# A change to a kernel

A Trainium2 kernel in raw Bass. Each change is traced through the code before it is run; then its result is given, and at the end why.

## The inputs

From the reference program:

~~~python
D_MODEL = 1024
BATCH = 1
SEQ = 256
DEPTH = 2
CHUNK = 64
Q_BLOCK = 128
LN_EPS = 1e-5
DEEPNORM_ALPHA = (2 * DEPTH) ** 0.25
DEEPNORM_BETA = (8 * DEPTH) ** -0.25
D_FF = 2816
FFN_RES = 0.5
H_A = 8
HD_A = 64
ROT_A = HD_A // 4
ROPE_THETA = 500000.0
A_W = H_A * 2 * HD_A
H_B = 16
P_B = 64
D_INNER = H_B * P_B
G_B = 2
N_B = 128
CONV_B = 4
CONV_DIM = D_INNER + 2 * G_B * N_B
H_C = 16
HD_C = 64
C_W = H_C * HD_C
N_BRANCH = 3
BR_W = 1024
_SEGMENTS = (A_W, A_W, A_W, D_INNER, CONV_DIM, H_B, C_W, C_W, C_W, N_BRANCH * D_MODEL)
SPLIT_POINTS = tuple(int(v) for v in np.cumsum(_SEGMENTS)[:-1])
N_IN = int(sum(_SEGMENTS))
DEPTH_2 = 1
D_MIX = D_MODEL
HEAD_DIM = 64
GDN_HEADS = (D_MIX // 2) // HEAD_DIM
GDN_WIDTH = GDN_HEADS * HEAD_DIM
CONV_K = 4
SWA_Q_HEADS = (D_MIX // 2) // HEAD_DIM
SWA_KV_HEADS = 2
SWA_GROUP = SWA_Q_HEADS // SWA_KV_HEADS
SWA_Q_WIDTH = SWA_Q_HEADS * HEAD_DIM
SWA_KV_WIDTH = SWA_KV_HEADS * HEAD_DIM
WINDOW = 128
BLOCK = 128
N_GROUPS = 4
def setup_inputs(seed=0):
    out = dict(first_inputs(seed))
    for name, value in second_inputs(seed + 1).items():
        if name != "x":
            out[name + "_2"] = value
    return out
def setup_inputs(seed=0):
    import zlib
    import numpy as np
    out = dict(_drawn_inputs(seed))
    spreads = {}
    factors = {'gate_bias': 8.0,
     'diff_lambda': 3.077,
     'diff_subln_g': 8.0,
     'ssm_conv_b': 7.289,
     'ssm_D': 8.0,
     'ssm_norm_g': 8.0,
     'b_ada_2': 4.749,
     'gdn_out_norm_2': 3.968,
     'q_norm_2': 8.0,
     'k_norm_2': 8.0,
     'sinks_2': 64.0,
     'b_group_2': 24.557,
     'b_router_2': 27.769}
    for name, (base, spread) in spreads.items():
        noise = np.random.default_rng([zlib.crc32(name.encode()), seed]).standard_normal(out[name].shape)
        drawn = base * np.exp(spread * noise) if base else spread * noise
        out[name] = jnp.asarray(drawn.astype(out[name].dtype))
    for name, factor in factors.items():
        out[name] = (out[name] * factor).astype(out[name].dtype)
    return out
~~~

## The kernel

This version passes the check below. Parts that the changes do not touch are left out, as marked.

~~~python
from contextlib import ExitStack
import numpy as np
import concourse.bass as bass
from concourse import mybir
F32 = mybir.dt.float32
F32R = mybir.dt.float32r
I32 = mybir.dt.int32
ACT = mybir.ActivationFunctionType
ALU = mybir.AluOpType
AX = mybir.AxisListType
P = 128
TT = 2
TOK = P * TT
D = 1024
KT = D // P
# ... lines 16 to 22 left out
RMS_EPS = 1e-6
# ... lines 24 to 35 left out
EXPERTS, GROUPS, PER_GROUP = 32, 4, 8
ROUTE = GROUPS + EXPERTS
W2 = dict(qkv=0, z=3 * G2W, ab=4 * G2W, sq=4 * G2W + 2 * H2, skv=5 * G2W + 2 * H2)
LEVELS = 6
TILES = TT + GROUPS - 1
SLOTS = TILES * P
ADA_COLS = 6 * D // (2 * LAYERS)
NS, NH = 12, 6
CHUNK_COLS = 1024
R_XBC, R_GATES, R_QKC, R_MT, R_BRT, ROOM = 2048, 5192, 6984, 7240, 13128, 17224
R_SPARE = ROOM - D
R_PERM, R_SLOTS, R_WSLOT, R_H, R_ROUTE, R_PERM_T, R_PLAN = 6144, 7424, 8064, 8192, 10240, 10624, 11904
# ... lines 48 to 63 left out
    half, c = P // 2, np.arange(P // 2)[None, :]
# ... lines 65 to 67 left out
    half = ROT_A // 2
# ... lines 69 to 83 left out
    at, cols = 0, []
# ... lines 85 to 91 left out
N_CONSTS = CONSTS["slots"][0]
def build(nc, A, out, stop=99):
# ... lines 94 to 100 left out
    def sem(name):
        return ctx.enter_context(nc.semaphore(name))
    consts = sb("consts", [P, -(-N_CONSTS // 8) * 8])
# ... lines 104 to 108 left out
    merged = sb("merged", [P, TT, D])
    hidden = sb("hidden", [P, TT * D])
    small = sb("small", [P, 256])
    gate_row = sb("gate_row", [P, D])
    vecs = sb("vecs", [P, 1536])
    room = sb("room", [P, ROOM])
    ps = ctx.enter_context(nc.psum_tensor("ps", [P, 8, 512], F32))
    def const(name, rows=P):
        at, n = CONSTS[name]
        return consts[0:rows, at:at + n]
    ident = const("ident")
    def view(t, at, *dims):
        n = int(np.prod(dims))
        names = " ".join(f"d{i}" for i in range(len(dims)))
        return t[:, at:at + n].rearrange(f"p ({names}) -> p {names}", **{f"d{i}": d for i, d in enumerate(dims)})
# ... lines 124 to 128 left out
    tok_hi, tok_lo = over("tok_hi", [P, TT, D], "hidden"), over("tok_lo", [P, TT, D], "merged")
    perm = over("perm", [P, TT, SLOTS], "room", R_PERM)
# ... lines 131 to 140 left out
    def bc(ap, shape):
        return ap.to_broadcast(shape) if not isinstance(shape, int) else ap.to_broadcast([shape])
    def view_bank(b, *dims):
        names = " ".join(f"d{i}" for i in range(len(dims)))
        n = int(np.prod(dims))
        return ps[:, b, 0:n].rearrange(f"p ({names}) -> p {names}", **{f"d{i}": d for i, d in enumerate(dims)})
    full = [sem(f"full{s}") for s in range(NS)]
    rounded, split, used = sem("rounded"), sem("split"), sem("used")
    evac_act, evac_dve = sem("evac_act"), sem("evac_dve")
    pow_asked, pow_done = sem("pow_asked"), sem("pow_done")
    feat_turned, feat_rounded, feat_split = sem("to_features"), sem("feat_rounded"), sem("feat_split")
# ... lines 152 to 154 left out
        chunks = halves = evac_act = evac_dve = turns = powers = sums = 0
        pair = 1
        released = {0: (), 1: ()}
    plan = Counted()
    stream = []
    class Chunk:
        def __init__(self, pieces, cols=CHUNK_COLS):
# ... lines 162 to 189 left out
    def tick_dve(dve, c, i=None):
        if c.n + NH < len(stream):
            split_chunk(dve, stream[c.n + NH], i)
# ... lines 193 to 226 left out
        def __init__(self, src, dst):
            self.src, self.dst = src, dst
            self.number = plan.turns
            plan.turns += 1
        def value(self, kp):
            return 4 * self.number + kp + 1
# ... lines 233 to 241 left out
        def act(self, act, kp, bank):
            act.wait_ge(feat_turned, self.value(kp))
            nc.scalar.copy(self.dst[0][:, 2 * kp:2 * kp + 2, :], view_bank(bank, 2, TOK)).then_inc(feat_rounded, 1)
        def dve(self, dve, kp, bank):
            dve.wait_ge(feat_rounded, self.value(kp))
            k = slice(2 * kp, 2 * kp + 2)
            nc.vector.tensor_tensor(self.dst[1][:, k, :], view_bank(bank, 2, TOK), self.dst[0][:, k, :], ALU.subtract).then_inc(feat_split, 1)
    class TileTurn:
        def __init__(self):
            self.number = plan.turns
            plan.turns += 1
        def value(self, n):
            return 4 * self.number + n + 1
# ... lines 255 to 257 left out
        def bank(self, t, half):
            return 2 * t + half
        def parts(self, t, half):
            return [part[:, 4 * half:4 * half + 4, t * P:(t + 1) * P] for part in xT]
        def pe(self, pe, t, half):
            for kk in range(4):
                k = 4 * half + kk
                ins = pe.transpose(ps[:, self.bank(t, half), kk * P:(kk + 1) * P], x[:, t, k * P:(k + 1) * P], ident)
            ins.then_inc(feat_turned, 1)
        def act(self, act, t, half):
            act.wait_ge(feat_turned, self.value(2 * t + half))
            nc.scalar.copy(self.parts(t, half)[0], view_bank(self.bank(t, half), 4, P)).then_inc(feat_rounded, 1)
        def dve(self, dve, t, half):
            dve.wait_ge(feat_rounded, self.value(2 * t + half))
            hi_part, lo_part = self.parts(t, half)
            nc.vector.tensor_tensor(lo_part, view_bank(self.bank(t, half), 4, P), hi_part, ALU.subtract).then_inc(feat_split, 1)
    class TurnPair:
        def __init__(self, turn, half):
            self.turn, self.half = turn, half
            self.pair = plan.pair
            self.released = plan.released[self.pair]
            plan.released[self.pair] = ((feat_split, turn.value(2 * half + 1)),)
# ... lines 280 to 285 left out
        def act(self, act):
            for j in range(2):
                self.turn.act(act, 2 * self.half + j, 4 + 2 * self.pair + j)
        def dve(self, dve):
            for j in range(2):
                self.turn.dve(dve, 2 * self.half + j, 4 + 2 * self.pair + j)
    class Dense:
        def __init__(self, kind, w, col, n, stat, dst=None, gate=None, banks=None, evacs=(1, 1)):
# ... lines 294 to 317 left out
        def pe(self, pe, c, half, tiles=(0, 1)):
# ... lines 319 to 401 left out
    class Gated:
        LAST = 0
        def __init__(self, units, gate_up, down_rows, weight=None, gate=None, free=None, peeled=0, gap=None):
# ... lines 405 to 420 left out
        def gate_pieces(self, u, c):
            def pieces(slot, i):
                t = view(raw[slot], 0, 2, 2 * UF)
                gate, up = self.gate_up(u if i is None else i * 2 + u, 2 * c)
# ... lines 425 to 431 left out
        def await_sum(self, eng, t):
            if t == 0:
                eng.wait_ge(acc_ready, self.sum)
            else:
                eng.wait_ge(used, self.done)
        def halves(self, u, t, i):
            return (0 if i is None else i * 4) + (self.n + 2 * u + t + 1)
        def bank(self, u, t):
            return (6 if u == 0 else 4) + t
# ... lines 441 to 446 left out
        def pairs_of_units(self, eng, unit, last=None):
# ... lines 448 to 502 left out
        def pe(self, pe, before, norm):
            def gate_up(u, i, which=range(4)):
                for c in which:
                    self.chunk_products(pe, u, i, c, (0, 1))
# ... lines 507 to 604 left out
        def gated(self, dve, u, t, i):
            dve.wait_ge(sil_done, self.halves(u, t, i))
            if u:
                dve.wait_ge(hid_turned, self.halves(u - 1, t, i))
            nc.vector.tensor_tensor(hid[:, t, :], sil[:, t, :], ps[:, self.bank(u, t), UF:2 * UF], ALU.mult).then_inc(hid_done, 1)
# ... lines 610 to 678 left out
    cols2 = vecs[:, 1360:1432]
    mod_flat = vecs[:, 1300:1348]
    mod = view(vecs, 1300, 6, KT)
    scales = view(vecs, 1432, 2, KT)
    class ModulationPieces:
# ... lines 684 to 687 left out
        acc = room[:, KT * ADA_COLS:(KT + 1) * ADA_COLS]
        gaps = 0
        TILES = ADA_COLS // P
# ... lines 691 to 703 left out
    class Gap:
        BANK = 5
        def __init__(self):
            self.first = pieces.gaps
            pieces.gaps += 1
            self.number = pieces.gaps
            plan.released[0] = ((pieces.copied, self.number),)
# ... lines 711 to 733 left out
                ins = pe.matmul(ps[:, self.BANK, tile:tile + 1], pieces.acc[:, tile * P:(tile + 1) * P], const("ones")[:, 0:1], start=True, stop=True)
            if part:
                ins.then_inc(pieces.summed, 1)
        def dve(self, dve):
            dve.wait_ge(pieces.summed, self.number)
            n = pieces.TILES
            nc.vector.tensor_copy(mod_flat[:, self.first * n:(self.first + 1) * n], ps[:, self.BANK, 0:n]).then_inc(pieces.copied, 1)
    norm_par = sem("norm_par")
    ln_added, ln_squared, ln_done = (sem(f"ln_{n}") for n in ("added", "squared", "done"))
    class Norm:
        def __init__(self, l, nth, source, r, g, b, before, gap, turned=True):
# ... lines 745 to 758 left out
        def add(self, dve, t):
            self.source.await_sum(dve, t)
            acc = ps[:, 2 * t:2 * t + 2, :].rearrange("p a b -> p (a b)")
# ... lines 762 to 782 left out
        def power(self, pool, t):
            pool.wait_ge(pow_asked, self.power_of(t))
            nc.gpsimd.tensor_tensor(small[:, 32 + t:33 + t], small[:, 30 + t:31 + t], const("minus_half")[:, 0:1], ALU.pow).then_inc(pow_done, 1)
        def turn(self, pe, t, half):
# ... lines 787 to 794 left out
        def square(self, act, t):
# ... lines 796 to 806 left out
    class Merge:
        def __init__(self, l, nth, r):
            self.l, self.nth, self.r = l, nth, r
            self.wb = A["w_branch"][l:l + 1, r].rearrange("z k n -> (z k) n")
            self.gates = merged if nth == 0 else view(room, R_GATES, TT, D)
            self.gate, self.branch = [], []
# ... lines 813 to 820 left out
        def added(self, half):
# ... lines 822 to 847 left out
    class DiffAttention:
# ... lines 849 to 851 left out
        w_turned, wT_done, out_done, squared, ready = (sem(f"a_{n}") for n in ("w_turned", "wT", "out", "squared", "ready"))
        BANK_Q, BANK_K, BANK_S = 0, 1, 2
        qkv = view(room, 0, 3, TT, D)
# ... lines 855 to 867 left out
        def __init__(self, l):
            self.l = l
            plan.powers += 1
            self.power = plan.powers
# ... lines 872 to 876 left out
        def pool(self, pool):
            pool.wait_ge(pow_asked, self.power)
            nc.gpsimd.tensor_tensor(self.st[:, 32:48], self.st[:, 16:32], const("minus_half")[:, 0:16], ALU.pow).then_inc(pow_done, 1)
# ... lines 880 to 1008 left out
    class StickBreaking:
# ... lines 1010 to 1015 left out
        lg = [view(room, R_GATES + 768 * j, 3, 2, P) for j in range(2)]
# ... lines 1017 to 1019 left out
        def __init__(self, l):
            self.l = l
# ... lines 1022 to 1033 left out
        def sums(self, pe, j):
# ... lines 1035 to 1038 left out
            ones, from_ = self.sum_ones[:, 0:P], self.sum_ones[:, P:2 * P]
# ... lines 1040 to 1108 left out
    class Convolve:
        first, added, done = sem("conv_first"), sem("conv_added"), sem("conv_done")
        count = 0
        def __init__(self, src, dst, taps, bias):
            self.src, self.dst, self.taps, self.bias = src, dst, taps, bias
            self.n = Convolve.count
            Convolve.count += CONV_GROUPS
# ... lines 1116 to 1141 left out
    class Scan:
# ... lines 1143 to 1146 left out
        spread, seg = sem("b_spread"), sem("b_seg")
# ... lines 1148 to 1167 left out
        def __init__(self, l):
            self.l = l
            plan.powers += 1
            self.power = plan.powers
            self.convolve = Convolve(xbc, self.conv, self.cw, True)
# ... lines 1173 to 1189 left out
        def pool(self, pool):
            pool.wait_ge(pow_asked, self.power)
            nc.gpsimd.tensor_tensor(self.st[:, 8:12], self.st[:, 4:8], const("minus_half")[:, 0:4], ALU.pow).then_inc(pow_done, 1)
# ... lines 1193 to 1227 left out
        def bank(self, q):
            return 2 - 2 * (q % 2)
# ... lines 1230 to 1310 left out
                V.tensor_tensor(o3[:, 0:3:2, :], c3[:, 0:3:2, :], bc(const("upto").unsqueeze(1), [P, 2, P]), ALU.mult)
# ... lines 1312 to 1323 left out
        def dve_weights(self, dve, q):
            dve.wait_ge(self.exped, self.nth(q))
            c_b = self.cbm[:, q // 2, :].rearrange("p (b n) -> p b n", b=3)
            nc.vector.tensor_tensor(self.e[q % 2], self.e[q % 2], bc(c_b.unsqueeze(2), [P, 3, 4, P]), ALU.mult).then_inc(self.weighed, 1)
# ... lines 1328 to 1353 left out
    class OutProduct:
        def __init__(self, l, w):
# ... lines 1356 to 1369 left out
        def await_sum(self, eng, t):
            if t == 0:
                eng.wait_ge(acc_ready, self.sum)
            else:
                eng.wait_ge(used, self.done)
        def pe(self, pe, which, tiles=(0, 1)):
# ... lines 1376 to 1388 left out
    class Mixer:
        STICK = 5
        def __init__(self, l, turn_x):
# ... lines 1392 to 1396 left out
            qkv, qk_c, v_c = DiffAttention.qkv, StickBreaking.qk, StickBreaking.v
# ... lines 1398 to 1836 left out
    def ffn(l, w_in, w_out, gate, before, gap):
        v_in = layer_of(A[w_in], l).rearrange("(k p) n -> p k n", p=P)
        v_out = layer_of(A[w_out], l)
        def gate_up(u, k):
            v = v_in[:, k:k + 2, :]
            return v[:, :, bass.ds(u * UF, UF)], v[:, :, bass.ds(u * UF + FF, UF)]
        def down_rows(u, c):
            return v_out[bass.ds(u * UF + c * P, P), :]
        return Gated(UNITS, gate_up, down_rows, gate=gate, free=(pieces.copied, before.number) if before else (pieces.turned, 2) if gap.first == 0 else None, gap=gap)
    turn_x = ToFeatures(x, xT)
    class Layer:
        def __init__(self, l, before, gap):
# ... lines 1849 to 1873 left out
        def act(self, act):
            self.ffn1.act(act, self.norm1)
            self.mixer.act(act, self.norm2)
            self.ffn2.act(act, self.norm3)
# ... lines 1878 to 1913 left out
    layers = []
# ... lines 1915 to 1921 left out
    def power(nth):
        return powers_before + nth + 1
# ... lines 1924 to 1926 left out
    router_w = view(vecs, 352, KT, ROUTE)
    router_b = vecs[:, 640:676]
# ... lines 1929 to 1934 left out
    gates2 = ln_par
# ... lines 1936 to 1941 left out
        for t in range(TT):
            pool.dma_start(pos_i[:, t:t + 1], A["positions_2"][:, t * P:(t + 1) * P].rearrange("b p -> p b")).then_inc(cols_par, 16)
# ... lines 1944 to 1950 stand in the diff
                    ins = pe.matmul(ps[:, 2 * g + k // 4, (k % 4) * P:(k % 4 + 1) * P], mod[:, 2 + 3 * g, k:k + 1].to_broadcast([P, P]), ident,
                                    start=True, stop=True)
            ins.then_inc(self.spread, 1)
        def act(self, act):
            act.wait_ge(self.spread, self.SPREAD)
            nc.scalar.copy(gates2.rearrange("p a b -> p (a b)"), ps[:, 0:4, :].rearrange("p a b -> p (a b)")).then_inc(self.spread, 1)
        def dve(self, dve):
            V = nc.vector
            dve.drain()
# ... lines 1960 to 1970 stand in the diff
            self.number = plan.turns
            plan.turns += 1
        def value(self, kp):
            return 4 * self.number + kp + 1
# ... lines 1975 to 1988 stand in the diff
        def power_at(self, t):
            return power(self.power) if t else layers[-1].norm3.power_of(0) + 1
        def power_tile(self, pool, t):
            pool.wait_ge(pow_asked, self.power_at(t))
            nc.gpsimd.tensor_tensor(small[:, 4 + t:5 + t], small[:, 2 + t:3 + t], const("minus_half")[:, 0:1], ALU.pow).then_inc(pow_done, 1)
        def norm_tile(self, dve, t):
            dve.wait_ge(pow_done, self.power_at(t))
            for q in range(4):
                c = slice(q * D // 4, (q + 1) * D // 4)
                nc.vector.tensor_scalar(merged[:, t, c], x[:, t, c], small[:, 4 + t:5 + t], None, ALU.mult).then_inc(self.normed, 1)
        def square(self, act, t):
# ... lines 2000 to 2002 left out
            nc.scalar.activation(self.h.rearrange("p k n -> p (k n)")[:, t * D:(t + 1) * D], x[:, t, :], ACT.Square, accum_out=small[:, t:t + 1]).then_inc(self.squared, 1)
        def split_features(self, dve):
            V = nc.vector
            for kp in range(4):
                k = slice(2 * kp, 2 * kp + 2)
                dve.wait_ge(feat_rounded, self.value(kp))
                V.tensor_copy(xT[0][:, k, :], self.h[:, k, :])
# ... lines 2010 to 2073 stand in the diff
    kv_s = view(room, 5200, TT, 2 * KV2 * HD2)
    w_2 = A["w_in_2"].rearrange("z k n -> (z k) n")
    mod_mix = Modulate(0, 0)
    class DeltaRule:
# ... lines 2078 to 2081 left out
        CW, TOKEN0, SQUARED, AB_LOG, BETA, EXPS, GATE, OUT_SQUARED = 1, 2, 3, 4, 5, 6, 7, 8
# ... lines 2083 to 2137 left out
            nc.gpsimd.tensor_tensor(self.rs_, self.ss, const("minus_half")[:, 0:32], ALU.pow).then_inc(pow_done, 1)
# ... lines 2139 to 2163 left out
                nc.gpsimd.tensor_tensor(self.rs_[:, c], self.ss[:, c], const("minus_half")[:, 0:H2], ALU.pow).then_inc(pow_done, 1)
# ... lines 2165 to 2531 left out
    class Project:
        def __init__(self):
# ... lines 2534 to 2549 left out
        def tick_dve(self, dve, b, *chunks):
            for c in chunks:
                if b.chunks[c].n + NH < self.last:
                    tick_dve(dve, b.chunks[c])
        def pe(self, pe):
# ... lines 2555 to 2560 stand in the diff
            self.chunks_pe(pe, self.sq, range(2))
            delta.pe_tokens(pe, 0)
# ... lines 2563 to 2577 left out
        def act(self, act):
            qkv = self.qkv
# ... lines 2580 to 2604 left out
            delta.act_exps(act)
            modulation.act(act)
            self.z.evacuate_act(act)
# ... lines 2608 to 2614 stand in the diff
                conv.dve(dve, g, 1)
                self.tick_dve(dve, qkv[g + 1], 1)
                conv.dve(dve, g, 2)
# ... lines 2618 to 2637 left out
    class TurnBranches(ToFeatures):
        ORDER = (2, 3, 0, 1)
        def value(self, kp):
            return 4 * self.number + self.ORDER.index(kp) + 1
    class WindowAttention:
        squared, normed, scaled, roped, gated = (sem(f"s_{n}") for n in ("squared", "normed", "scaled", "roped", "gated"))
# ... lines 2644 to 2648 left out
        half = HD2 // 2
# ... lines 2650 to 2654 left out
        junk = view(xT_lo_work, 0, TT * (H2 + KV2), HD2)
# ... lines 2656 to 2659 left out
        ang, turns = (view(sil[:, i, :], 0, 2, TT, HD2 // 2) for i in range(2))
        turn = TurnBranches(br, brT)
# ... lines 2662 to 2765 left out
            nc.gpsimd.tensor_tensor(self.rs_, self.ss, const("minus_half")[:, 0:20], ALU.pow).then_inc(self.normed, 1)
# ... lines 2767 to 2830 left out
        def dve_peaks(self, dve, g, tiles=(0, 1)):
# ... lines 2832 to 2850 left out
        def dve_out(self, dve, g):
# ... lines 2852 to 2854 left out
            for t in range(TT):
                ins = nc.vector.tensor_tensor(br[:, t, G2W + 256 * g:G2W + 256 * (g + 1)].rearrange("p (h d) -> p h d", d=HD2), o[:, t],
                                              bc(self.inv[g][:, t, :].unsqueeze(2), [P, self.GQ, HD2]), ALU.mult)
# ... lines 2858 to 2865 stand in the diff
        hot = view(room, R_ROUTE + 100, TT, GROUPS)
        cnt = view(room, R_ROUTE + 120, TT, PER_GROUP)
        prod = view(room, R_ROUTE + 160, TT, GROUPS, PER_GROUP)
        ing, hot1, hot2, tmp = (view(room, R_ROUTE + 256 + 16 * i, TT, PER_GROUP) for i in range(4))
# ... lines 2870 to 2876 left out
        weights = view(room, R_WSLOT, TILES, PER_GROUP)
        def __init__(self, turn):
            self.turn = turn
            self.gathers = plan.turns
            plan.turns += 3
        def gathered(self, n):
            return 4 * self.gathers + n
        def load(self, pool):
            at, n = CONSTS["slots"]
# ... lines 2886 to 2906 stand in the diff
                for n, (t, src) in enumerate(parts):
                    ins = pe.matmul(ps[:, k // 2, k % 2 * TOK:(k % 2 + 1) * TOK], src[:, t, k * P:(k + 1) * P], perm[:, t, 0:TOK], start=(n == 0), stop=(n == 3))
                if k % 2:
                    ins.then_inc(feat_turned, 1)
            pe.wait_ge(self.chosen, self.SLOTTED_ALL)
            for k in range(KT):
                if 2 <= k < 6:
                    pe.wait_ge(feat_rounded, self.gathered(k - 1))
                elif k >= 6:
                    pe.wait_ge(feat_rounded, self.gathered(4 + k - 5))
# ... lines 2917 to 2930 stand in the diff
                    ins = pe.transpose(ps[:, 2 + i % 4 // 2, i % 2 * TOK + t * P:i % 2 * TOK + (t + 1) * P], perm[:, t, i * P:(i + 1) * P].bitcast(F32), ident)
            ins.then_inc(slots_turned, 1)
# ... lines 2933 to 2940 left out
        def act(self, act):
            act.wait_ge(self.chosen, self.MAXED)
            nc.scalar.activation(self.sub, self.sub, ACT.Exp).then_inc(self.softened, 1)
        def act_soft(self, act):
            act.wait_ge(self.chosen, self.DIFFED)
# ... lines 2946 to 2948 left out
        def act_first(self, act):
            for k in range(KT):
                act.wait_ge(feat_turned, self.gathered(k // 2 + 1))
                ins = self.affine(Modulate.h[:, k, :], ps[:, k // 2, k % 2 * TOK:(k % 2 + 1) * TOK], k)
                if k % 2:
                    ins.then_inc(feat_rounded, 1)
        def act_rest(self, act, ks):
            for k in ks:
                act.wait_ge(feat_turned, self.gathered(4 + k + 1))
                self.affine(rank_h[:, :, k, :], view_bank(self.bank(k), GROUPS - 1, P), k).then_inc(feat_rounded, 1)
        def first_of(self, dve, hot, values, top, n):
# ... lines 2960 to 2962 left out
            for t in range(TT):
                V.tensor_tensor_scan(self.cnt[:, t, 0:n], const("ones")[:, 0:n], hot[:, t, :], 0.0, ALU.mult, ALU.add)
            dve.drain()
# ... lines 2966 to 2973 stand in the diff
            dve.drain()
            V.tensor_tensor(self.sub, gl, bc(self.gm.unsqueeze(2), [P, TT, GROUPS]), ALU.subtract).then_inc(self.chosen, 1)
            self.first_of(dve, self.hot, gl, self.gm, GROUPS).then_inc(self.chosen, 1)
# ... lines 2977 to 2985 left out
            dve.wait_ge(self.counted, self.COUNTED)
# ... lines 2987 to 3038 left out
        def dve_combine(self, dve):
            V = nc.vector
            dve.wait_ge(self.softened, 1)
            V.tensor_reduce(self.gs, self.sub, AX.X, ALU.add)
            dve.wait_ge(self.softened, 2)
# ... lines 3044 to 3050 left out
            dve.drain()
            V.tensor_tensor(self.hot1, self.hot1, bc(self.w1.unsqueeze(2), [P, TT, PER_GROUP]), ALU.mult)
# ... lines 3053 to 3061 stand in the diff
            plan.sums += 1
            self.sum, self.turn = plan.sums, turn
            w = A["w_out_2"].rearrange("z k n -> (z k) n")
# ... lines 3065 to 3075 stand in the diff
                w = ch.parts(2, 512)
                if tiles[0] == 0:
                    pe.wait_ge(split, ch.n + 1)
                    pe.wait_ge(feat_split, self.turn.value(c))
# ... lines 3080 to 3083 left out
                if tiles[-1] == 1:
                    ins.then_inc(used, 1)
            return ins
        def pe(self, pe):
            window.pe_branches(pe, (2, 3))
# ... lines 3089 to 3095 stand in the diff
                round_chunk(act, ch)
        def round_below(self, act):
# ... lines 3098 to 3102 left out
        def act(self, act):
            for ch in self.chunks[0:2]:
                tick_act(act, ch)
        def dve(self, dve):
            tick_dve_next(dve, self.chunks[0])
            tick_dve(dve, self.chunks[1])
    slots_turned, slotsT_done = sem("slots_turned"), sem("slotsT_done")
    y_gated, y_rounded, y_split, returned, x_done = (sem(n) for n in ("y_gated", "y_rounded", "y_split", "returned", "x_done"))
    class Experts:
        TURN_SLOTS, TURN_LAST, RETURN = 10, 12, 27
        REST = 2
        def __init__(self, router):
# ... lines 3115 to 3128 left out
        def gate_pieces(self, u, c):
            def pieces(slot, i):
                t = view(raw[slot], 0, 2, 2 * UF)
                gate, up = (self.expert(n, u)[:, 2 * c:2 * c + 2, :] for n in ("w_gate_2", "w_up_2"))
# ... lines 3133 to 3145 left out
        def bank(self, u, j):
            return (6 if u == 0 else 4) + self.place(u, j)
# ... lines 3148 to 3165 left out
        def gate_up(self, pe, u, which=range(4)):
# ... lines 3167 to 3211 left out
        def down_last(self, pe):
            u = EXPERTS - 1
            pe.wait_ge(hidT_done, self.half(u, 0))
            for half in range(2):
                for c, ch in enumerate(self.Dn[u]):
# ... lines 3217 to 3219 left out
                    if half == 1:
                        ins.then_inc(used, 1)
# ... lines 3222 to 3225 left out
        def bring_back(self, pe, t, half, tiles):
            for i in tiles:
                for part in (y_hi[i], y_lo[i]):
                    ins = pe.matmul(ps[:, self.sum_bank(t, half), :], permT[:, i, t * P:(t + 1) * P], part[:, half * 512:(half + 1) * 512],
                                    start=(i == 0 and part is y_hi[0]), stop=(i == TILES - 1 and part is y_lo[i]), skip_group_check=True)
            return ins
# ... lines 3232 to 3242 stand in the diff
                self.gate_up(pe, u)
                self.down(pe, u - 1)
# ... lines 3245 to 3262 left out
        def act(self, act):
            router = self.router
# ... lines 3265 to 3300 left out
        def dve(self, dve):
            V, router = nc.vector, self.router
# ... lines 3303 to 3305 left out
            def gate_sums(u):
                dve.wait_ge(used, self.Dn[u][-1].used)
                for tile in self.tiles(u):
                    b = self.sums(tile)
                    V.tensor_tensor(y_sum[tile][:], ps[:, b:b + 2, :].rearrange("p a b -> p (a b)"), gates2[:, 1, :], ALU.mult).then_inc(y_gated, 1)
            def split_sums(tile):
                dve.wait_ge(y_rounded, tile + 1)
                V.tensor_tensor(y_lo[tile][:], y_sum[tile][:], y_hi[tile][:], ALU.subtract).then_inc(y_split, 1)
            router.dve(dve)
            router.dve_first(dve)
            for n in range(NH):
# ... lines 3317 to 3319 left out
                elif n == 2:
                    router.dve_combine(dve)
# ... lines 3322 to 3328 stand in the diff
                    if u:
                        dve.wait_ge(hid_turned, self.half(u, j) - 2)
# ... lines 3331 to 3339 left out
                for j in range(len(self.tiles(u))):
                    at = self.place(u, j)
                    dve.wait_ge(hidT_rounded, self.half(u, j))
                    V.tensor_tensor(hidT[1][:, at], ps[:, 6 + at, 0:UF].rearrange("p (k n) -> p k n", k=2), hidT[0][:, at], ALU.subtract).then_inc(hidT_done, 1)
# ... lines 3344 to 3346 left out
            for half in range(2):
# ... lines 3348 to 3350 left out
                else:
                    dve.wait_ge(used, self.Dn[-1][-1].used)
                V.tensor_tensor(y_sum[tile][:, cols], ps[:, self.sums(tile) + half, :], gates2[:, 1, cols], ALU.mult).then_inc(y_gated, 1)
                dve.wait_ge(y_rounded, TILES + half)
                V.tensor_tensor(y_lo[tile][:, cols], y_sum[tile][:, cols], y_hi[tile][:, cols], ALU.subtract).then_inc(y_split, 1)
            for half in range(2):
                cols = slice(half * 512, (half + 1) * 512)
                for t in range(TT):
# ... lines 3359 to 3365 stand in the diff
    SECOND = [(mod_mix, proj_2, delta, out_2, mod_ffn, experts)]
    in_par, warm_set = sem("in_par"), sem("warm_set")
# ... lines 3368 to 3373 left out
    def _(sp):
        sp.dma_start(ident, A["shape_constants"][:, 0:P]).then_inc(in_par, 16)
# ... lines 3376 to 3382 left out
        for n, (half, t) in enumerate((half, t) for half in range(2) for t in range(TT)):
# ... lines 3384 to 3388 left out
    def _(pe):
# ... lines 3390 to 3394 left out
        for kp in range(4):
# ... lines 3396 to 3406 left out
    def _(act):
        for half in range(2):
# ... lines 3409 to 3411 left out
        for kp in range(4):
# ... lines 3413 to 3424 left out
    def _(dve):
        nc.vector.memset(warm, 0.0).then_inc(warm_set, 1)
        for kp in range(4):
# ... lines 3428 to 3438 left out
    def _(pool):
# ... lines 3440 to 3470 left out
~~~

## The check

Each version is built for the chip and then run in the instruction-level simulator with its race detector on. The run must end, and the outputs must be finite and agree with the reference within bounds. A version can fail by a data race, a semaphore race, a deadlock, NaN or inf, wrong values, a read of memory that it has not written, or a refusal by the build. The simulator fills memory that was never written with NaN and refuses most reads of bytes that still belong to an earlier tile.

## Change 1, to the kernel above

~~~diff
--- before.py
+++ after.py
@@ -1944,7 +1944,7 @@
     COLS_PAR = 16 * 12
     class Modulation:
         spread = sem("mod_spread")
-        SPREAD, COPIED = 1, 2
+        READY, SPREAD, COPIED = 1, 2, 3
         def pe(self, pe):
             for g in range(2):
                 for k in range(KT):
@@ -1960,11 +1960,12 @@
             V.tensor_tensor(mod_flat, mod_flat, cols2[:, KT:7 * KT], ALU.add)
             dve.drain()
             for g in range(2):
-                V.scalar_tensor_tensor(out=scales[:, g, :], in0=mod[:, 1 + 3 * g, :], scalar=1.0, in1=cols2[:, (7 + g) * KT:(8 + g) * KT],
-                                       op0=ALU.add, op1=ALU.mult)
+                ins = V.scalar_tensor_tensor(out=scales[:, g, :], in0=mod[:, 1 + 3 * g, :], scalar=1.0, in1=cols2[:, (7 + g) * KT:(8 + g) * KT],
+                                             op0=ALU.add, op1=ALU.mult)
+            ins.then_inc(self.spread, 1)
     modulation = Modulation()
     class Modulate:
-        added, squared, normed, tok_rounded = sem("mod_added"), sem("mod_squared"), sem("mod_normed"), sem("mod_tok_rounded")
+        squared, normed = sem("mod_squared"), sem("mod_normed")
         h = view(room, 8192, KT, TOK)
         def __init__(self, g, power):
             self.g, self.power = g, power
@@ -1975,14 +1976,6 @@
         def await_k(self, pe, k, tiles):
             if k % 2 == 0:
                 pe.wait_ge(feat_split, self.value(k // 2))
-        def add_gated(self, dve, gate):
-            for t in range(TT):
-                acc = ps[:, 2 * t:2 * t + 2, :].rearrange("p a b -> p (a b)")
-                out_2.await_sum(dve, t)
-                nc.vector.tensor_tensor(merged[:, t, :], gates2[:, gate, :], acc, ALU.mult)
-                dve.drain()
-                nc.vector.tensor_tensor(x[:, t, :], x[:, t, :], merged[:, t, :], ALU.add).then_inc(self.added, 1)
-            dve.drain()
         def ask(self, dve, t):
             dve.wait_ge(self.squared, t + 1)
             nc.vector.tensor_scalar(small[:, 2 + t:3 + t], small[:, t:t + 1], 1.0 / D, RMS_EPS, ALU.mult, ALU.add).then_inc(pow_asked, 1)
@@ -2010,64 +2003,117 @@
                 dve.drain()
                 V.tensor_tensor(xT[1][:, k, :], self.h[:, k, :], xT[0][:, k, :], ALU.subtract).then_inc(feat_split, 1)
         def dve(self, dve):
-            V = nc.vector
-            if self.g == 0:
-                self.norm_tile(dve, 1)
-                self.split_features(dve)
-                for u in (-2, -1):
-                    for c in layers[-1].ffn2.Dn[u]:
-                        tick_dve(dve, c)
-                return
-            self.add_gated(dve, 0)
-            dve.wait_ge(self.squared, 3)
-            V.tensor_scalar(small[:, 2:4], small[:, 0:2], 1.0 / D, RMS_EPS, ALU.mult, ALU.add).then_inc(pow_asked, 1)
-            dve.wait_ge(pow_done, power(self.power))
-            for q in range(4):
-                c = slice(q * D // 4, (q + 1) * D // 4)
-                for t in range(TT):
-                    ins = V.tensor_scalar(merged[:, t, c], x[:, t, c], small[:, 4 + t:5 + t], None, ALU.mult)
-                ins.then_inc(self.normed, 1)
-            for t in range(TT):
-                dve.wait_ge(self.tok_rounded, t + 1)
-                V.tensor_tensor(tok_lo[:, t, :], merged[:, t, :], tok_hi[:, t, :], ALU.subtract).then_inc(feat_split, 2)
+            self.norm_tile(dve, 1)
+            self.split_features(dve)
+            for u in (-2, -1):
+                for c in layers[-1].ffn2.Dn[u]:
+                    tick_dve(dve, c)
         def pool(self, pool):
-            if self.g == 0:
-                self.power_tile(pool, 1)
-                return
-            pool.wait_ge(pow_asked, power(self.power))
-            nc.gpsimd.tensor_tensor(small[:, 4:6], small[:, 2:4], const("minus_half")[:, 0:2], ALU.pow).then_inc(pow_done, 1)
+            self.power_tile(pool, 1)
         def turn_pair(self, pe, kp, t):
             for kk in range(2):
                 k, at = 2 * kp + kk, kk * TOK + t * P
                 ins = pe.transpose(ps[:, kp, at:at + P], merged[:, t, k * P:(k + 1) * P], ident)
             return ins
         def pe(self, pe):
-            if self.g == 0:
-                for kp in range(4):
-                    pe.wait_ge(self.normed, kp + 1)
-                    self.turn_pair(pe, kp, 0)
+            router.shifts(pe)
             for kp in range(4):
-                pe.wait_ge(self.normed, 4 * self.g + 4 + kp + 1)
-                if self.g:
-                    self.turn_pair(pe, kp, 0)
+                pe.wait_ge(self.normed, kp + 1)
+                self.turn_pair(pe, kp, 0)
+            for kp in range(4):
+                pe.wait_ge(self.normed, 4 + kp + 1)
                 self.turn_pair(pe, kp, 1).then_inc(feat_turned, 1)
         def act(self, act):
-            if self.g:
-                for t in range(TT):
-                    act.wait_ge(self.added, t + 1)
-                    ins = nc.scalar.activation(self.h.rearrange("p k n -> p (k n)")[:, t * D:(t + 1) * D], x[:, t, :], ACT.Square, accum_out=small[:, t:t + 1])
-                ins.then_inc(self.squared, 1)
-            else:
-                self.square(act, 1)
+            self.square(act, 1)
             for k in range(KT):
                 act.wait_ge(feat_turned, self.value(k // 2))
                 ins = nc.scalar.activation(self.h[:, k, :], ps[:, k // 2, (k % 2) * TOK:(k % 2 + 1) * TOK], ACT.Identity,
                                            bias=mod[:, 3 * self.g, k:k + 1], scale=scales[:, self.g, k:k + 1])
                 if k % 2:
                     ins.then_inc(feat_rounded, 1)
-            if self.g:
-                for t in range(TT):
-                    nc.scalar.copy(tok_hi[:, t, :], merged[:, t, :]).then_inc(self.tok_rounded, 1)
+    class Residual:
+        added, squared, tok_rounded = sem("res_added"), Modulate.squared, sem("res_tok_rounded")
+        SQUARED = TT
+        h = Modulate.h
+        junk = view(room, 0, TT, D)
+        ms, r = small[:, 2:4], small[:, 4:6]
+        def __init__(self, power):
+            self.powers = (power, power + 1)
+            self.number = plan.turns
+            plan.turns += 1
+        def value(self, t, half):
+            return 4 * self.number + 2 * t + half + 1
+        def bank(self, t, half):
+            return 4 + 2 * t + half
+        def cols(self, half):
+            return slice(half * 512, (half + 1) * 512)
+        def turn_half(self, pe, t, half):
+            pe.wait_ge(self.added, 2 * t + half + 1)
+            for kk in range(4):
+                k = 4 * half + kk
+                ins = pe.transpose(ps[:, self.bank(t, half), kk * P:(kk + 1) * P], x[:, t, k * P:(k + 1) * P], ident)
+            ins.then_inc(feat_turned, 1)
+        def pe(self, pe):
+            self.turn_half(pe, 1, 0)
+            router.logits(pe, 0, range(0, 5))
+            self.turn_half(pe, 1, 1)
+            router.logits(pe, 0, range(5, KT))
+            router.logits(pe, 1, range(KT))
+        def square(self, act, t, cols, at):
+            nc.scalar.activation(self.junk[:, t, cols], x[:, t, cols], ACT.Square, accum_out=small[:, at:at + 1]).then_inc(self.squared, 1)
+        def copy_half(self, act, t, half):
+            act.wait_ge(feat_turned, self.value(t, half))
+            nc.scalar.copy(self.h[:, 4 * half:4 * half + 4, t * P:(t + 1) * P], view_bank(self.bank(t, half), 4, P)).then_inc(feat_rounded, 1)
+        def act(self, act):
+            act.wait_ge(self.added, 2)
+            self.square(act, 0, slice(0, D), 0)
+            act.wait_ge(self.added, 3)
+            self.square(act, 1, self.cols(0), 1)
+            for half in range(2):
+                self.copy_half(act, 0, half)
+            self.copy_half(act, 1, 0)
+            act.wait_ge(self.added, 4)
+            self.square(act, 1, self.cols(1), 6)
+            self.copy_half(act, 1, 1)
+            for t in range(TT):
+                act.wait_ge(pow_done, power(self.powers[t]))
+                nc.scalar.mul(tok_hi[:, t, :], x[:, t, :], self.r[:, t:t + 1]).then_inc(self.tok_rounded, 1)
+        def gated(self, dve, t, half):
+            out_2.await_half(dve, t, half)
+            nc.vector.tensor_tensor(merged[:, t, self.cols(half)], gates2[:, 0, self.cols(half)], ps[:, 2 * t + half, :], ALU.mult)
+        def add(self, dve, t, half):
+            c = self.cols(half)
+            nc.vector.tensor_tensor(x[:, t, c], x[:, t, c], merged[:, t, c], ALU.add).then_inc(self.added, 1)
+        def dve(self, dve):
+            V = nc.vector
+            for half in range(2):
+                self.gated(dve, 0, half)
+            dve.drain()
+            for half in range(2):
+                self.add(dve, 0, half)
+            self.gated(dve, 1, 0)
+            dve.drain()
+            self.add(dve, 1, 0)
+            dve.wait_ge(self.squared, self.SQUARED + 1)
+            V.tensor_scalar(self.ms[:, 0:1], small[:, 0:1], 1.0 / D, RMS_EPS, ALU.mult, ALU.add).then_inc(pow_asked, 1)
+            self.gated(dve, 1, 1)
+            dve.drain()
+            self.add(dve, 1, 1)
+            dve.wait_ge(self.squared, self.SQUARED + 2)
+            V.tensor_scalar(small[:, 7:8], small[:, 1:2], float(D * RMS_EPS), None, ALU.add)
+            dve.drain()
+            dve.wait_ge(self.squared, self.SQUARED + 3)
+            V.tensor_scalar(self.ms[:, 1:2], small[:, 6:7], small[:, 7:8], 1.0 / D, ALU.add, ALU.mult).then_inc(pow_asked, 1)
+        def pool(self, pool):
+            for t in range(TT):
+                pool.wait_ge(pow_asked, power(self.powers[t]))
+                nc.gpsimd.tensor_tensor(self.r[:, t:t + 1], self.ms[:, t:t + 1], const("minus_half")[:, 0:1], ALU.pow).then_inc(pow_done, 1)
+            pool.drain()
+            for t in range(TT):
+                pool.wait_ge(self.tok_rounded, t + 1)
+                nc.gpsimd.tensor_scalar(merged[:, t, :], x[:, t, :], self.r[:, t:t + 1], None, ALU.mult)
+                pool.drain()
+                nc.gpsimd.tensor_tensor(tok_lo[:, t, :], merged[:, t, :], tok_hi[:, t, :], ALU.subtract).then_inc(feat_split, 2)
     z_2 = view(room, 0, TT, G2W)
     q_s = view(room, 1024, TT, G2W)
     ab_2 = view(room, 2048 + CT * (TOK + CONV - 1), TT, 2 * H2)
@@ -2555,6 +2601,7 @@
             delta.pe_taps(pe)
             self.chunks_pe(pe, self.qkv[0], range(4))
             pe.wait_ge(delta.act_step, delta.CW)
+            pe.wait_ge(router.shifts_done, 1)
             self.chunks_pe(pe, self.qkv[1], range(4))
             self.chunks_pe(pe, self.qkv[2], range(4))
             self.chunks_pe(pe, self.skv, range(3))
@@ -2608,7 +2655,9 @@
         def dve(self, dve):
             qkv, conv = self.qkv, delta.convolve
             window.angles(dve)
-            self.tick_dve(dve, qkv[0], 0, 1, 2, 3)
+            self.tick_dve(dve, qkv[0], 0, 1)
+            router.dve_shifts(dve)
+            self.tick_dve(dve, qkv[0], 2, 3)
             qkv[0].evacuate_dve(dve)
             for g in range(2):
                 self.tick_dve(dve, qkv[g + 1], 0)
@@ -2858,8 +2907,11 @@
             if g == KV2 - 1:
                 ins.then_inc(self.ready, 1)
     class Router:
-        counted, chosen, softened = (sem(f"r_{n}") for n in ("counted", "chosen", "softened"))
-        LOGITS, COUNTED, WEIGHED = 1, 2, 3
+        counted, chosen, softened, shifts_done = (sem(f"r_{n}") for n in ("counted", "chosen", "softened", "shifts"))
+        SHIFTED, LOGITS, COUNTED, WEIGHED, WEIGHED_ALL = 1, 2, 4, 5, 6
+        LOGIT_BANK = 0
+        scaled = view(vecs, 860, KT, ROUTE)
+        shift = vecs[:, 1150:1150 + ROUTE]
         MAXED, HOT, BASE, SLOTTED, SLOTTED_ALL, DIFFED, COMBINED, WEIGHTS = range(1, 9)
         lg = view(room, R_ROUTE, TT, ROUTE)
         sub = view(room, R_ROUTE + 80, TT, GROUPS)
@@ -2886,21 +2938,36 @@
             pool.dma_start(self.slots, A["shape_constants"][:, at:at + n]).then_inc(cols_par, 16)
         def bank(self, k):
             return (4 + k) if k < 2 else k - 2 if k < 6 else k - 2
+        def shifts(self, pe):
+            pe.wait_ge(modulation.spread, modulation.READY)
+            for k in range(KT):
+                ins = pe.matmul(ps[:, 6, 0:ROUTE], mod[:, 3, k:k + 1].to_broadcast([P, P]), router_w[:, k, :], start=(k == 0), stop=(k == KT - 1))
+            ins.then_inc(self.counted, 1)
+        def dve_shifts(self, dve):
+            V = nc.vector
+            dve.wait_ge(self.counted, self.SHIFTED)
+            V.tensor_tensor(self.shift, ps[:, 6, 0:ROUTE], router_b, ALU.add)
+            V.tensor_tensor(self.scaled, router_w, bc(scales[:, 1, :].unsqueeze(2), [P, KT, ROUTE]), ALU.mult).then_inc(self.shifts_done, 1)
+        def logits(self, pe, t, ks):
+            for k in ks:
+                if k % 4 == 0:
+                    pe.wait_ge(feat_rounded, self.turn.value(t, k // 4))
+                ins = pe.matmul(ps[:, self.LOGIT_BANK, t * ROUTE:(t + 1) * ROUTE], Modulate.h[:, k, t * P:(t + 1) * P], self.scaled[:, k, :],
+                                start=(k == 0), stop=(k == KT - 1))
+            if ks[-1] == KT - 1:
+                ins.then_inc(self.counted, 1)
+        def keep_busy(self, pe, n):
+            for _ in range(n):
+                pe.matmul(ps[:, 7, :], const("ones"), consts[:, 0:512], start=True, stop=True)
         def pe(self, pe):
-            h = Modulate.h
-            for t in range(TT):
-                for k in range(KT):
-                    if t == 0 and k % 2 == 0:
-                        pe.wait_ge(feat_rounded, self.turn.value(k // 2))
-                    ins = pe.matmul(ps[:, 4, t * ROUTE:(t + 1) * ROUTE], h[:, k, t * P:(t + 1) * P], router_w[:, k, :], start=(k == 0), stop=(k == KT - 1))
-            ins.then_inc(self.counted, 1)
+            self.keep_busy(pe, 1)
             pe.wait_ge(self.chosen, self.HOT)
-            pe.matmul(ps[:, 5, 0:GROUPS], const("upto"), self.hot[:, 0, :], start=True, stop=True)
-            pe.matmul(ps[:, 5, GROUPS:2 * GROUPS], const("upto"), self.hot[:, 1, :], start=True, stop=False)
-            pe.matmul(ps[:, 5, GROUPS:2 * GROUPS], const("ones"), self.hot[:, 0, :], start=False, stop=True)
-            pe.matmul(ps[:, 5, 2 * GROUPS:3 * GROUPS], const("ones"), self.hot[:, 0, :], start=True, stop=False)
-            pe.matmul(ps[:, 5, 2 * GROUPS:3 * GROUPS], const("ones"), self.hot[:, 1, :], start=False, stop=True).then_inc(self.counted, 1)
-            pe.wait_ge(feat_split, self.turn.value(3))
+            counts = ps[:, 5, 0:3 * GROUPS]
+            pe.matmul(counts[:, 0:2 * GROUPS], const("upto"), self.hot.rearrange("p t g -> p (t g)"), start=True, stop=False, skip_group_check=True)
+            pe.matmul(counts[:, GROUPS:3 * GROUPS], const("ones"), bc(self.hot[:, 0:1, :], [P, TT, GROUPS]), start=False, stop=False, skip_group_check=True)
+            pe.matmul(counts[:, 2 * GROUPS:3 * GROUPS], const("ones"), self.hot[:, 1, :], start=False, stop=True, skip_group_check=True).then_inc(self.counted, 1)
+            self.keep_busy(pe, 4)
+            pe.wait_ge(feat_split, self.turn.value(1, 1))
             pe.wait_ge(self.chosen, self.SLOTTED)
             parts = [(t, s) for t in range(TT) for s in (tok_hi, tok_lo)]
             for k in range(KT):
@@ -2917,14 +2984,16 @@
                 for n, (t, src) in enumerate(parts):
                     ins = pe.matmul(ps[:, self.bank(k), 0:3 * P], src[:, t, k * P:(k + 1) * P], perm[:, t, TOK:SLOTS], start=(n == 0), stop=(n == 3))
                 ins.then_inc(feat_turned, 1)
-        def weigh(self, pe):
-            pe.wait_ge(self.chosen, self.COMBINED)
-            pe.wait_ge(feat_rounded, self.gathered(4 + 6))
-            for i in range(TILES):
+        def weigh(self, pe, tiles):
+            if tiles[0] == 0:
+                pe.wait_ge(self.chosen, self.COMBINED)
+                pe.wait_ge(feat_rounded, self.gathered(4 + 6))
+            for i in tiles:
                 for t in range(TT):
                     ins = pe.matmul(ps[:, 3, i * PER_GROUP:(i + 1) * PER_GROUP], perm[:, t, i * P:(i + 1) * P].bitcast(F32), self.hot1[:, t, :],
                                     start=(t == 0), stop=(t == TT - 1))
-            ins.then_inc(self.counted, 1)
+            if tiles[-1] in (TT - 1, TILES - 1):
+                ins.then_inc(self.counted, 1)
         def turn_slots(self, pe, tiles):
             for i in tiles:
                 for t in range(TT):
@@ -2966,8 +3035,11 @@
             return V.scalar_tensor_tensor(out=hot, in0=self.cnt[:, :, 0:n], scalar=1.0, in1=hot, op0=ALU.is_equal, op1=ALU.mult)
         def dve(self, dve):
             V = nc.vector
-            dve.wait_ge(self.counted, self.LOGITS)
-            V.tensor_tensor(self.lg, view_bank(4, TT, ROUTE), bc(router_b.unsqueeze(1), [P, TT, ROUTE]), ALU.add)
+            for t in range(TT):
+                dve.wait_ge(self.counted, self.LOGITS + t)
+                dve.wait_ge(pow_done, power(self.turn.powers[t]))
+                V.scalar_tensor_tensor(out=self.lg[:, t, :], in0=ps[:, self.LOGIT_BANK, t * ROUTE:(t + 1) * ROUTE], scalar=self.turn.r[:, t:t + 1],
+                                       in1=self.shift, op0=ALU.mult, op1=ALU.add)
             dve.drain()
             gl = self.lg[:, :, 0:GROUPS]
             V.tensor_reduce(self.gm, gl, AX.X, ALU.max)
@@ -3053,9 +3125,10 @@
             V.tensor_tensor(self.hot2, self.hot2, bc(self.w2.unsqueeze(2), [P, TT, PER_GROUP]), ALU.mult)
             dve.drain()
             V.tensor_tensor(self.hot1, self.hot1, self.hot2, ALU.add).then_inc(self.chosen, 1)
-        def dve_weights(self, dve):
-            dve.wait_ge(self.counted, self.WEIGHED)
-            nc.vector.tensor_copy(self.weights, view_bank(3, TILES, PER_GROUP)).then_inc(self.chosen, 1)
+        def dve_weights(self, dve, tiles):
+            dve.wait_ge(self.counted, self.WEIGHED if tiles[0] == 0 else self.WEIGHED_ALL)
+            i = slice(tiles[0], tiles[-1] + 1)
+            nc.vector.tensor_copy(self.weights[:, i], view_bank(3, TILES, PER_GROUP)[:, i]).then_inc(self.chosen, 1)
             dve.drain()
     class SecondOut:
         def __init__(self, turn):
@@ -3065,11 +3138,11 @@
             self.order = [(o, c) for kh in (1, 0) for o in range(2) for c in (2 * kh, 2 * kh + 1)]
             self.chunks = [Chunk(column_pieces(w, o * 512, 512, 2 * c, 2)) for o, c in self.order]
             self.done = self.chunks[-1].used
-        def await_sum(self, eng, t):
+        def await_half(self, eng, t, half):
             if t == 0:
                 eng.wait_ge(acc_ready, self.sum)
             else:
-                eng.wait_ge(used, self.done)
+                eng.wait_ge(used, self.done if half else self.chunks[5].used)
         def products(self, pe, which, tiles):
             for j in which:
                 (o, c), ch = self.order[j], self.chunks[j]
@@ -3089,7 +3162,10 @@
             self.products(pe, range(4), (0, 1))
             window.pe_branches(pe, (0, 1))
             self.products(pe, range(4, 8), (0,)).then_inc(acc_ready, 1)
-            self.products(pe, range(4, 8), (1,))
+            self.products(pe, range(4, 7), (1,))
+            mod_ffn.turn_half(pe, 0, 0)
+            mod_ffn.turn_half(pe, 0, 1)
+            self.products(pe, (7,), (1,))
         def round_above(self, act):
             assert [c.hi_slot for c in self.chunks[0:NH]] == [3, 4, 5, 0, 1, 2]
             for ch in self.chunks[0:3]:
@@ -3232,11 +3308,17 @@
         def pe(self, pe):
             self.router.pe(pe)
             self.gate_up(pe, 0)
-            self.router.weigh(pe)
+            self.router.weigh(pe, range(TT))
             pe.wait_ge(feat_rounded, self.router.gathered(12))
-            self.gate_up(pe, 1, range(0, 2))
+            self.gate_up(pe, 1, range(0, 1))
+            self.router.weigh(pe, range(2, 3))
+            self.gate_up(pe, 1, range(1, 2))
             self.turn_hidden(pe, 0)
-            self.gate_up(pe, 1, range(2, 4))
+            self.gate_up(pe, 1, range(2, 3))
+            self.router.weigh(pe, range(3, 4))
+            self.gate_up(pe, 1, range(3, 4))
+            self.router.weigh(pe, range(4, 5))
+            pe.wait_ge(self.router.chosen, self.router.WEIGHTS + 1)
             self.down(pe, 0)
             self.turn_hidden(pe, 1)
             for u in range(2, EXPERTS):
@@ -3322,7 +3404,9 @@
             for u, before, after in self.order():
                 ticks(before)
                 if u == 0:
-                    router.dve_weights(dve)
+                    router.dve_weights(dve, range(TT))
+                elif u == 1:
+                    router.dve_weights(dve, range(TT, TILES))
                 for j, tile in enumerate(self.tiles(u)):
                     at = self.place(u, j)
                     dve.wait_ge(sil_done, self.half(u, j))
@@ -3359,7 +3443,7 @@
                     dve.wait_ge(returned, 2 * half + t + 1)
                     V.tensor_tensor(x[:, t, cols], x[:, t, cols], ps[:, self.sum_bank(t, half), :], ALU.add).then_inc(x_done, 1)
     window = WindowAttention()
-    mod_ffn = Modulate(1, 4)
+    mod_ffn = Residual(4)
     router = Router(mod_ffn)
     out_2 = SecondOut(window.turn)
     experts = Experts(router)
~~~

### Trace

1. Hunks in order.
 - Modulation: adds READY=1 on `spread` (DVE); SPREAD and COPIED become 2 and 3.
 - Modulate: loses its g=1 paths, `added` and `tok_rounded`; its `pe` first calls `router.shifts` (bank 6).
 - Residual: new. It turns x in banks 4 to 7, writes junk at room 0..2047, h at room 8192, small 0..7, and uses `res_added`, `squared`, `feat_*`, `pow_*`.
 - Project: PE waits `shifts_done`; DVE runs `dve_shifts` after two ticks.
 - Router: logits in bank 0, scaled at vecs 860..1147, shift at 1150..1185, `counted` renumbered 1..6, `keep_busy` in bank 7, counts in bank 5 as one overlapping group, `weigh` split by tiles (bank 3), `lg` by scalar_tensor_tensor, `dve_weights` split.
 - SecondOut: `await_half`, with turns placed before product 7.
 - Experts: `weigh` interleaved with `gate_up(1)`, and a wait for chosen >= 9.
 - `mod_ffn = Residual(4)`.

2. `spread`: can PE, DVE and ACT increments be confused? DVE adds 1 after both `scales` writes. `router.shifts` waits for 1 at the start of `mod_mix.pe`. The PE increment gives 2, ACT waits for 2 and makes it 3. The call sites of `modulation.pe` and `modulation.dve` are left out. With the PE call after `mod_mix.pe`, each increment follows the previous one.

3. Shifts: the matmul sums mod[:,3,k] times router_w over eight k into bank 6, columns 0..35, and `counted` becomes 1. DVE waits for 1, adds router_b, and forms router_w times scales[:,1]. `shifts_done` rises on the second DVE instruction. PE waits for it before `qkv[1]`. Algebra: r·Σ x·s·w + Σ m·w + b equals the logits of the affine features. Bias index 3 and scale index 1 match the old g=1. Vecs 860..1185 is disjoint from 352..675, 1300..1347 and 1360..1447; other users of vecs are left out.

4. SecondOut: `order` is j0..3 with c=2,3 and j4..7 = (0,0),(0,1),(1,0),(1,1). Output half 0 of tile 1 is finished after j5, which `chunks[5].used` names. PE does j4..6 for tile 1, then `turn_half(0,0)` waits for added>=1. DVE reaches that from `acc_ready`, raised before those products, so there is no cycle. Chunks 6 and 7 are split by the two ticks of `out_2.dve`. While DVE reads bank 2, PE may write bank 3: different banks.

5. Residual counts. `added` goes 1,2 (tile 0), 3, 4. ACT waits 2, 3, then copies (0,0), (0,1), (1,0), then waits 4. PE turns (1,0) after added 3 and (1,1) after added 4. `feat_turned` and `feat_rounded` rise in the order that `value` assumes, 4n+1..4n+4. `squared` starts at 2 from mod_mix and becomes 3, 4, 5, as DVE waits. `feat_split` rises by 2 twice on Pool, reaching 4n+4, which is what `self.turn.value(1, 1)` asks for.

6. Mean square of tile 1: small[7] = small[1] + D·eps, drain, then (small[6]+small[7])/D. This is right. Power indices 4 and 5 each match one ask and one pow. Pool drains before using r as a scalar. Its overwrite of merged follows `tok_rounded`, which on ACT comes after the copy of (1,1), hence after added 4 and DVE's last read of merged. The in-place subtract is elementwise.

7. Could junk or h overwrite data still read by product 7? Both are written after `acc_ready`, when the branches are turned. The place of brT is left out, so this stays open.

8. Counts in bank 5: the first matmul has start over columns 0..7. The second, without start, adds on 4..7 and overwrites 8..11, whose bits the start cleared. The third adds on 8..11. The totals equal the old ones. The Trainium skill supports this: bits are cleared over the bank, then act per column. Bank 5 was evacuated before the logits. Bank 7 for `keep_busy` was evacuated before tile 1's k=4 logits.

9. Logits in bank 0. Is old data still read there? `gated(0,0)` precedes added 1, hence the first turn, copy and logit. That closes on `pe.wait_ge(self.added, 2 * t + half + 1)`.

10. Is the bank shared between tiles in time? PE issues `router.logits(pe, 0, range(5, KT))`, whose last matmul makes `counted` 2, then at once `router.logits(pe, 1, range(KT))` into `ps[:, 0, 36:72]`. The waits of tile 1 are only for feat_rounded (1,0) and (1,1), both ACT copies. DVE in `Router.dve` with t=0 waits `counted` >= 2 and pow_done of power 4, then reads `ps[:, 0, 0:36]`. No PE wait names that DVE read, and DVE does not wait for `counted` 3 before it. The read of bank 0 and the eight tile-1 writes to bank 0 are unordered, over all four quadrants.

11. Could timing or program order keep them apart? DVE reaches the router after squared 5. ACT makes squared 5 just before copy_half(1,1), and PE needs that copy for k=4..7 of tile 1. DVE has one small tensor_scalar left, with pow 4 asked long before. So DVE's read falls around PE's k=0..7 writes. The columns are disjoint, but the Trainium skill's PSUM page says that two engines on one bank and quadrant collide whatever the address, and that guarding must be by bank. The old code wrote both tiles before its one increment, so its DVE read came after every write.

12. The split `weigh` repeats the pattern. `counted` 5 follows tiles 0 and 1, and DVE then reads bank 3, columns 0..15. PE continues to `weigh(range(2, 3))` on bank 3, columns 16..23, with only a gathered(12) wait and the waits inside `gate_up` between them. No printed line orders the copy first. The wait for chosen >= 9 guards only `down(0)`.

13. Deadlock at chosen 9: DVE's second `dve_weights` needs `counted` 6, reached after `gate_up(1)` without `down(0)`. The body of `order()` is left out, so the ticks placed before u=1 cannot be checked.

14. Weighing: the counts, algebra and buffer lifetimes that are printed agree. The fault met first is the bank 0 overlap of step 10, with bank 3 after it. Both have disjoint bytes, so only a check by bank reports them, which leaves real room for a pass. The forecast is a PSUM bank conflict between tile 1's PE logits and DVE's read of tile 0's logits.

Verdict before the run: it fails with a data race (chance of passing: 44 in 100).

### Result

The version failed with a data race.

~~~text
PsumBankConflict: PSUM bank conflict (core 0): DVE READ(ps) and the earlier PE WRITE(ps) both use PSUM bank 0, partitions 0-31, and nothing orders them: the earlier instruction is PE instruction #9428 and engine DVE is only synchronized with PE instructions through #9420.
Prior Instruction I-12133 :  PE Matmult out=[dt.float32@ps_set+36:[[4096, 128], [1, 36]]] in=[dt.float32@vecs_set+1112:[[1536, 128], [1, 36]], dt.float32@room_set+10112:[[17224, 128], [1, 128]]] start_tensor_calc=False stop_tensor_calc=True tile_size=(128, 128) tile_position=(0, 0)  update:S[r_counted]++1
Current Instruction I-20239 : DVE TensorScalarPtr wait:S[pow_done]>=22 out=[dt.float32@room_set+10240:[[17224, 128], [1, 36]]] in=[dt.float32@ps_set:[[4096, 128], [1, 36]], dt.float32@small_set+4:[[256, 128], [1, 1]], dt.float32@vecs_set+1150:[[1536, 128], [1, 36]]] op0=AluOpType.mult reverse0=False op1=AluOpType.add reverse1=False apply_transpose=False is_tensor_scalar_addr=False is_scalar_tensor_tensor=True is_tensor_tensor_scan=False negate_second_output=False 
~~~

## Trying a fix

Step 10 found it: PE #9428 (I-12133, columns 36..71) is tile 1's last logit matmul, I-20239 DVE's tile 0 read; DVE is synchronized only through #9420. Bank 1 separates them. Step 12's bank 3 overlap needs PE to wait for chosen 8.

~~~diff
--- before.py
+++ after.py
@@ -2953,5 +2953,5 @@
                 if k % 4 == 0:
                     pe.wait_ge(feat_rounded, self.turn.value(t, k // 4))
-                ins = pe.matmul(ps[:, self.LOGIT_BANK, t * ROUTE:(t + 1) * ROUTE], Modulate.h[:, k, t * P:(t + 1) * P], self.scaled[:, k, :],
+                ins = pe.matmul(ps[:, self.LOGIT_BANK + t, t * ROUTE:(t + 1) * ROUTE], Modulate.h[:, k, t * P:(t + 1) * P], self.scaled[:, k, :],
                                 start=(k == 0), stop=(k == KT - 1))
             if ks[-1] == KT - 1:
@@ -3039,5 +3039,5 @@
                 dve.wait_ge(self.counted, self.LOGITS + t)
                 dve.wait_ge(pow_done, power(self.turn.powers[t]))
-                V.scalar_tensor_tensor(out=self.lg[:, t, :], in0=ps[:, self.LOGIT_BANK, t * ROUTE:(t + 1) * ROUTE], scalar=self.turn.r[:, t:t + 1],
+                V.scalar_tensor_tensor(out=self.lg[:, t, :], in0=ps[:, self.LOGIT_BANK + t, t * ROUTE:(t + 1) * ROUTE], scalar=self.turn.r[:, t:t + 1],
                                        in1=self.shift, op0=ALU.mult, op1=ALU.add)
             dve.drain()
@@ -3311,8 +3311,8 @@
             self.router.weigh(pe, range(TT))
             pe.wait_ge(feat_rounded, self.router.gathered(12))
-            self.gate_up(pe, 1, range(0, 1))
+            self.gate_up(pe, 1, range(0, 2))
+            self.turn_hidden(pe, 0)
+            pe.wait_ge(self.router.chosen, self.router.WEIGHTS)
             self.router.weigh(pe, range(2, 3))
-            self.gate_up(pe, 1, range(1, 2))
-            self.turn_hidden(pe, 0)
             self.gate_up(pe, 1, range(2, 3))
             self.router.weigh(pe, range(3, 4))
~~~

Bank 1 is free: `gated(0, 1)` reads it before `added` 2, and the gather writes it after SLOTTED. Tile 2's weighing now follows DVE's first copy from bank 3. The new wait stands after `turn_hidden(pe, 0)`, which likely already needs DVE work behind that copy, so a deadlock is unlikely. No count changes. The left-out tick order and the lifetimes of `vecs` and `room` remain the main risks. Chance of passing: 82 in 100.

The patched version passed the check.

The run confirms that the two patched places satisfy the check; the patched version was not run on a chip. The patch cures the fault: tile 1's logits may still overlap DVE's first read in time, but in another bank. The bank 3 edit, which no run tested alone, gives up tile 2's place before `gate_up(pe, 1, range(1, 2))`. "needs PE to wait for chosen 8" is too strong: another bank would also do. What `turn_hidden` waits for was guessed.

## Why change 1 failed

The deciding rule is on the Trainium skill's PSUM page: accesses of two engines must be ordered by bank and quadrant, not by address. Before the change, one increment followed both tiles' logits, and one followed all the weighing, so each DVE read came after all of the products that it shared a bank with.

On a chip the run would be harmed whenever the accesses overlap in time: the page gives `PSUM_COLLISION`, status 1004 and mostly wrong data for the reader.

The trace in hindsight. Steps 10 and 11 decided it.

Step 8 is false in "Bank 5 was evacuated before the logits": tile 0's k=0..3 wait only for `self.turn.value(t, 0)`. Bank 5 is known empty from k=4, whose wait covers the copy of (0,1). The counts come later, so nothing follows from it.

Step 12's second conflict, bank 3 shared by `weigh(range(2, 3))` and the first `dve_weights`, is neither shown nor refuted by a run: the first run stopped before it, and the patched version orders the pair.

The pass also settles step 13's doubt for the patched version, which keeps the wait for 9. Steps 2, 3, 7 and 13 left parts open on omitted lines; the pass bears them out in the simulator only.

To carry over. When one completion count is split per tile so that another engine can read the first tile early, check that the producer's next tile writes a different PSUM bank or other quadrants, or that a wait on either side orders its writes and that read, since disjoint columns of one bank do not separate the engines.
